# A change to a kernel

A Trainium2 kernel in raw Bass. Each change is traced through the code before it is run; then its result is given, and at the end why.

## The inputs

From the reference program:

~~~python
D_MODEL = 1024
BATCH = 1
SEQ = 512
DEPTH = 1
SSM_CH = 16
D_SSM = 512
SSM_GROUPS = D_SSM // SSM_CH
SSM_STATE = 64
N_HEADS = 8
HEAD_DIM = 64
D_ATTN = N_HEADS * HEAD_DIM
D_MIX = D_SSM + D_ATTN
IDX_HEADS = 8
IDX_DIM = 64
TOPK_MAX = 256
Q_BLOCK = 128
D_FF = 2816
CONV_W = 3
ROPE_THETA = 10000.0
EPS = 1e-6
D_IN_PROJ = D_SSM + 3 * D_ATTN + IDX_HEADS * IDX_DIM + IDX_DIM + IDX_HEADS
kernel_name = "hymba_s5_dsa_convffn_adaln"
~~~

The reference program's inputs, by name, type and shape:

~~~text
x: float32 [1, 512, 1024]
c: float32 [1, 1024]
positions: int32 [1, 512]
w_ada: float32 [1, 1024, 6144]
b_ada: float32 [1, 6144]
norm_mix: float32 [1, 1024]
w_in: float32 [1, 1024, 2632]
ssm_log_dt: float32 [1, 32]
ssm_a_re: float32 [1, 32, 64]
ssm_a_im: float32 [1, 32, 64]
ssm_b_re: float32 [1, 32, 64, 16]
ssm_b_im: float32 [1, 32, 64, 16]
ssm_c_re: float32 [1, 32, 16, 64]
ssm_c_im: float32 [1, 32, 16, 64]
ssm_d: float32 [1, 512]
ssm_w_glu: float32 [1, 512, 512]
ssm_b_glu: float32 [1, 512]
q_norm: float32 [1, 64]
k_norm: float32 [1, 64]
out_norm_ssm: float32 [1, 512]
out_norm_attn: float32 [1, 512]
w_out: float32 [1, 1024, 1024]
norm_ffn: float32 [1, 1024]
w_up: float32 [1, 1024, 5632]
conv_w: float32 [1, 3, 5632]
conv_b: float32 [1, 5632]
w_down: float32 [1, 2816, 1024]
~~~

## The kernel

This version passes the check below. Parts that the changes do not touch are left out, as marked.

~~~python
import math
from contextlib import ExitStack
import numpy as np
import concourse.bass as bass
from concourse import mybir
F32 = mybir.dt.float32
F32R = mybir.dt.float32r
I32 = mybir.dt.int32
ALU = mybir.AluOpType
ACT = mybir.ActivationFunctionType
AX = mybir.AxisListType.X
P = 128
SEQ, D_MODEL = 512, 1024
TT, KD = SEQ // P, D_MODEL // P
HEADS, HD = 8, 64
HALF = HD // 2
CH, GROUPS, STATE = 16, 32, 64
GP = GROUPS // 2
GH = GP // 2
NG = 2 * GH
CHUNK = 8
NCH = SEQ // CHUNK
# ... lines 23 to 46 left out
U_TAIL, U_QI, U_U, U_K, U_Q, U_V, U_GLU, U_OUT = 0, 1, 3, 5, 7, 9, 11, 12
U_UP = U_OUT + 4
U_DOWN = U_UP + 2 * UPS
# ... lines 50 to 59 stand in the diff
          ssm_b_im, ssm_c_re, ssm_c_im, ssm_d, ssm_w_glu, ssm_b_glu, q_norm, k_norm, out_norm_ssm,
          out_norm_attn, w_out, norm_ffn, w_up, conv_w, conv_b, w_down, inv_freq, out):
    u_dram = nc.dram_tensor("u_dram", (SEQ, 512), F32, kind="Internal").ap()
    y_dram = nc.dram_tensor("y_dram", (SEQ, 512), F32, kind="Internal").ap()
    lag_dram = nc.dram_tensor("lag_dram", (CH, GROUPS, 2 * CHUNK - 1, CH), F32, kind="Internal").ap()
    with ExitStack() as ctx:
        def sb(name, shape, dt=F32, stack=ctx):
# ... lines 67 to 69 left out
        bank = [ctx.enter_context(nc.psum_tensor(f"bank{i}", [P, 512], F32)) for i in range(8)]
# ... lines 71 to 74 left out
        ident = sb("ident", [P, P])
# ... lines 76 to 88 left out
        s5_mem = sb("s5_mem", [P, 8192])
        mixer = ExitStack()
        arena = sb("arena", [P, ARENA], stack=mixer)
        def cut(a, *shape):
            n = math.prod(shape)
            assert a + n <= ARENA
            v = arena[:, a:a + n]
            names = "abcd"[:len(shape)]
            if len(shape) == 1:
                return v
            return v.rearrange(f"p ({' '.join(names)}) -> p {' '.join(names)}",
                               **{k: s for k, s in zip(names, shape)})
        KEYS = [P * (t + 1) for t in range(TT)]
        KEYS_AT = [sum(KEYS[:t]) for t in range(TT)]
        q_t, k_t = cut(0, 4, SEQ), cut(2048, 4, SEQ)
        v_tok = cut(4096, TT, 512)
        y_attn, y_ssm = cut(6144, TT, 512), cut(8192, TT, 512)
        pre, rot = cut(12800, TT, 512), cut(14848, TT, 512)
        tmp = cut(16896, 512)
        relu = cut(17408, 2, 512)
        score = [cut(19880 + KEYS_AT[t], KEYS[t]) for t in range(TT)]
        bias = [cut(21160, P)] + score[1:]
        rope = cut(22440, 6, TT, HD)
# ... lines 112 to 118 stand in the diff
        ada_first_acc = cut(16384, 4, 512)
        ada_next = [cut(0, KD, 512), cut(6144, KD, 512)]
        ada_next_acc = cut(23976, 2, 512)
        ada_late = [cut(0, KD, 512), cut(12032, KD, 512)]
        gate2_w = [cut(7168, KD, 512), cut(3072, KD, 512)]
        ada_late_acc = [cut(20480 + 512 * i, 512) for i in range(4)]
        gate2_acc = [cut(25512, 512), cut(25000, 512)]
        logit = cut(10240, LOGITS, 512)
        prob, prob_t = cut(14336, 2, 512), cut(15360, 2, 512)
        lag_w = [cut(16384, 2, GH, CHUNK + 1, CH), cut(12032, 2, GH, CHUNK + 1, CH)]
        turn = cut(8192, 2, GP, NCH)
        s5_b, s5_c = cut(21288, 2, GP, CH), cut(21800, 2, GP, CH)
        power = cut(19072, 2, CHUNK + 1, GP)
        power_back = cut(19360, 2, CHUNK, GP)
        s5_bb = cut(22440, 2, GP, CH)
        s5_p = cut(18688, 24, GP)
        scan_r = cut(23336, GH, NCH)
        s5_v = [s5_mem[:, a:a + 2048].rearrange("p (g r n) -> p g r n", g=GH, r=2) for a in (0, 2048)]
# ... lines 137 to 149 stand in the diff
        chunk_in = chunk_rows.rearrange("c (i n) -> c i n", i=CHUNK)
        group_in = xh[NCH:2 * NCH, :, :].rearrange("c a n -> c (a n)").rearrange("c (g m) -> c g m", g=GROUPS)
        x_tok = cut(16384, TT, D_MODEL)
        h_t = xh[:].rearrange("p t n -> p (t n)").rearrange("p (k s) -> p k s", k=KD)
        h_sq, h_sq_sum = cut(16384, KD, 512), cut(23552, 512)
        out_tok = s5_mem[:, 0:TT * D_MODEL].rearrange("p (t n) -> p t n", t=TT)
        rstd_diag = cut(25000, TT, P)
# ... lines 157 to 178 left out
        work = stat[:, 256:384]
# ... lines 180 to 188 left out
        S = {n: sem(n) for n in (
# ... lines 190 to 192 left out
            "ada_acc_ready", "ada_acc_pool", "mod_ready", "mod1_ready", "x_t_ready", "x_t_read", "act_in_ready",
            "raw_loaded0", "raw_loaded1", "hi_ready", "lo_ready", "weights_used",
            "tail_read", "tail_t", "tail_t_read", "proj_ready", "proj_read", "rot_ready", "turned_ready", "turned_read", "u_stored",
# ... lines 196 to 202 stand in the diff
            "y_loaded", "gelu_ready", "g_t", "g_t_read", "glu_in", "glu_mm", "tanh_z", "glu_read", "y_ssm_ready",
            "ss_y_ready", "yn_ready", "mix_t", "mix_t_read", "mix_in", "out_mm", "h_ready", "ss_h_ready",
            "hn_ready", "h_t", "h_t_read", "mlp_in", "up_mm", "tap_ready", "conv_read", "conv_ready",
            "gelu_up", "ff32_ready", "ff_hi_ready", "ff_lo_ready", "down_mm", "down_scaled", "down_t",
            "sum_ready", "stored", "dve_chain", "act_chain", "pool_chain", "d_loaded", "x_again", "b_rows_loaded",
# ... lines 208 to 211 left out
        def source_of_v(E, link, half, scratch):
            gs = slice(GH * half, GH * (half + 1))
            vt, t1 = s5_vt[half], scratch.rearrange("p (g j h) -> p g j h", g=GH, j=CHUNK)
            br, bi = (s5_bb[:, i, gs].unsqueeze(2).broadcast_to([P, GH, CHUNK, CH]) for i in range(2))
            pr, pi = (power_back[:, i, :, gs].rearrange("p j g -> p g j").unsqueeze(3).broadcast_to(
# ... lines 217 to 225 left out
        def _(sp):
            def load(dst, src, s):
                sp.dma_start(dst, src).then_inc(S[s], 16)
            def unit(n, dst, src):
                if n >= 2:
                    sp.wait_ge(S["lo_ready"], n - 1)
                sp.dma_start(dst, src).then_inc(S[f"raw_loaded{n % 2}"], 16)
# ... lines 233 to 237 left out
            load(inv_bc, inv_freq[0].partition_broadcast(P), "bc_loaded")
            load(gq_bc, q_norm[0].partition_broadcast(P), "bc_loaded")
            load(gk_bc, k_norm[0].partition_broadcast(P), "bc_loaded")
            rows = lambda v, n: v.rearrange("(a p) -> a p", a=n)
            load(vec_rows[0:48, 0, :], rows(b_ada[0], 48), "rows_loaded")
            load(vec_rows[48:56, 0, :], rows(norm_mix[0], KD), "rows_loaded")
            load(vec_rows[56:64, 0, :], rows(norm_ffn[0], KD), "rows_loaded")
            load(vec_rows[64:68, 0, :], rows(out_norm_ssm[0], 4), "rows_loaded")
            load(vec_rows[68:72, 0, :], rows(out_norm_attn[0], 4), "rows_loaded")
            load(vec_rows[0:88, 1, :], conv_w[0, 0:2, :].rearrange("j (a p) -> (j a) p", p=P), "rows_loaded")
            load(vec_rows[0:44, 2, :], rows(conv_w[0, 2, :], 44), "rows_loaded")
            load(vec_rows[44:88, 2, :], rows(conv_b[0], 44), "rows_loaded")
            load(vec_rows[0:GP, 3, :], ssm_a_re[0].rearrange("(g q) p -> g (q p)", q=2), "rows_loaded")
# ... lines 251 to 257 stand in the diff
            sp.wait_ge(S["zero_ready"], 1)
            for i in range(2):
                sp.dma_start(lag_dram[:, NG * i:NG * (i + 1), 0:CHUNK - 1, :],
                             s5_mem[0:CH, 0:NG * (CHUNK - 1) * CH].rearrange("p (g l h) -> p g l h", g=NG, l=CHUNK - 1)
# ... lines 262 to 264 left out
            def later_ada(first, last):
                for n in range(first, last):
                    if n < 2:
                        sp.wait_ge(S["mod_ready"], 1)
                        dst = ada_next[n]
                    elif n < 6:
                        sp.wait_ge(*((S["y_attn_ready"], TT) if n < 4 else (S["ada_used"], n - 1)))
                        dst = ada_late[n % 2]
                    else:
                        sp.wait_ge(S["ada_used"], 6)
                        sp.wait_ge(S["mix_t"], KD)
# ... lines 276 to 279 left out
            for n0 in (U_QI, U_U, U_K, U_Q, U_V):
# ... lines 281 to 284 left out
                if n0 == U_QI:
                    sp.wait_ge(S["x_t_ready"], KD)
                    for i, (bsrc, csrc) in enumerate(((ssm_b_re, ssm_c_re), (ssm_b_im, ssm_c_im))):
                        for q in range(2):
                            load(c_rows[:, i, :, q, :], csrc[0].rearrange("(a g) h p -> (g h) a p", a=4), "c_rows_loaded")
                        load(s5_b[:, i], bsrc[0].rearrange("(g q) p h -> (q p) g h", q=2), "s5_loaded")
                if n0 == U_K:
                    for t in range(TT):
                        sp.wait_ge(S["proj_read"], 4 + t + 1)
                        sp.dma_start(u_dram[t * P:(t + 1) * P, :], v_tok[:, t, :]).then_inc(S["u_stored"], 16)
# ... lines 295 to 298 left out
            sp.wait_ge(S["c_t"], 1)
            sp.wait_ge(S["u_stored"], 16 * TT)
# ... lines 301 to 318 stand in the diff
            later_ada(2, 4)
            for n in range(2, 4):
# ... lines 321 to 323 left out
            with sp.Fori(0, UPS) as j:
                for kh in range(2):
                    sp.wait_ge(S["lo_ready"], j * 2 + (U_UP + kh - 1))
                    for s in range(2):
                        sp.dma_start(w_raw[:, (U_UP + kh) % 2, :].rearrange("p (k s n) -> p k s n", k=4, s=2)[:, :, s, :],
                                     w_up_k[:, 4 * kh:4 * kh + 4, s, bass.ds(j * 256, 256)]
                                     ).then_inc(S[f"raw_loaded{(U_UP + kh) % 2}"], 16)
            with sp.Fori(0, FT // 2 - 1, 2) as j:
                for i in range(2):
                    sp.wait_ge(S["lo_ready"], j + (U_DOWN + i - 1))
# ... lines 334 to 337 left out
            sp.wait_ge(S["lo_ready"], UNITS - 2)
# ... lines 339 to 342 left out
            for n in range(4):
                sp.wait_ge(S["sum_ready"], 2 * n + 2)
                sp.dma_start(out[0].rearrange("(a p) n -> p a n", p=P)[:, :, 256 * n:256 * n + 256],
                             out_tok[:, :, 256 * n:256 * n + 256]).then_inc(S["stored"], 16)
            sp.wait_ge(S["stored"], 64)
# ... lines 348 to 353 left out
        def _(pool):
            G = nc.gpsimd
            chain = [0]
            def link(ins):
                chain[0] += 1
                ins.then_inc(S["pool_chain"], 1)
                pool.wait_ge(S["pool_chain"], chain[0])
            def lo(slot, width=UNIT):
                nc.gpsimd.tensor_tensor(w_lo[:, slot, 0:width], w_raw[:, slot, 0:width],
                                        w_hi[:, slot, 0:width].bitcast(F32), ALU.subtract).then_inc(S["lo_ready"], 1)
# ... lines 364 to 367 left out
            nc.gpsimd.memset(s5_mem[:, 0:2048], 0.0).then_inc(S["zero_ready"], 1)
# ... lines 369 to 378 left out
            def future(t):
                pool.wait_ge(S["relu_used"], HEADS * t)
# ... lines 381 to 383 left out
            def weigh_lags(half):
                gs = slice(GH * half, GH * (half + 1))
# ... lines 386 to 399 left out
                G.tensor_scalar(o_i, o_i, -1.0, None, ALU.mult).then_inc(S["lag_w_ready"], 1)
            def turn_step(n):
# ... lines 402 to 422 left out
                if 2 * n == NCH:
                    ins.then_inc(S["turn_ready"], 1)
# ... lines 425 to 427 left out
            def sum_squares(m):
# ... lines 429 to 431 left out
                elif m > 1:
# ... lines 433 to 435 left out
                    else:
                        ins.then_inc(S["sq_summed"], 1)
            for n in range(U_UP + 2):
# ... lines 439 to 448 left out
                        turn_step(2 ** i)
                if n == U_OUT:
# ... lines 451 to 457 stand in the diff
                for i in range(2):
                    pool.wait_ge(S["hi_ready"], j + (U_UP + i + 1))
# ... lines 460 to 463 left out
        def _(act):
            chain = [0]
            def link(ins):
                chain[0] += 1
                ins.then_inc(S["act_chain"], 1)
                act.wait_ge(S["act_chain"], chain[0])
# ... lines 470 to 499 left out
            def results(nth, n_last, dst, width=512, before=None):
                for t in range(TT):
# ... lines 502 to 507 left out
                    nc.scalar.activation(dst[:, t, 0:width], bank[t][:, 0:width], ACT.Copy).then_inc(S["proj_read"], 1)
# ... lines 509 to 516 left out
            def squares(which):
                for t in range(TT):
                    n = 4 * which + t
                    act.wait_ge(S["proj_read"], 4 * (2 + which) + t + 1)
# ... lines 521 to 524 left out
            nc.scalar.activation(tail_t, bank[6][0:TAIL, :], ACT.Copy).then_inc(S["tail_read"], 1)
# ... lines 526 to 538 left out
            for r in range(2):
                for q in range(2):
                    hp = slice(64 * q, 64 * q + 64)
                    nc.scalar.activation(s5_c[hp, r],
                                         bank[5 + r][hp, :].rearrange("p (g q h) -> p g q h", g=GP, q=2)[:, :, q, :],
                                         ACT.Copy).then_inc(S["c_t_read"], 1)
            act.wait_ge(S["turned_ready"], 1)
            nc.scalar.activation(ki_hi[:], bank[4][:], ACT.Copy).then_inc(S["index_hi_ready"], 1)
            for t in range(TT):
                act.wait_ge(S["turned_ready"], t + 2)
                nc.scalar.activation(qi_hi[:, :, t * P:(t + 1) * P],
                                     bank[4 + (t + 1) % 2][:].rearrange("p (g t) -> p g t", g=4), ACT.Copy
                                     ).then_inc(S["index_hi_ready"], 1)
# ... lines 552 to 572 left out
            act.wait_ge(S["u_loaded"], 16)
            for i in range(2):
                gs = slice(NG * i, NG * (i + 1))
                nc.scalar.activation(
                    group_in[:, gs, :].rearrange("c g (i h) -> c g i h", i=CHUNK),
                    chunk_in.rearrange("c i (g h) -> c g i h", g=GROUPS)[:, gs], ACT.Copy).then_inc(S["u_grouped"], 1)
            def s5(stage, half, part):
                if stage == "x":
                    for k in (2 * half, 2 * half + 1):
                        act.wait_ge(S["x_turned"], k + 1)
                        if k == 0:
# ... lines 584 to 619 stand in the diff
                act.wait_ge(S["logit_ready"], i + 1)
                if i >= 2:
                    act.wait_ge(S["prob_turned"], i - 1)
# ... lines 623 to 625 left out
                if i in S5_AT:
                    s5(*S5_AT[i])
# ... lines 628 to 630 left out
            for k in range(4):
# ... lines 632 to 634 left out
                nc.scalar.activation(up32[:, k % 2, :], bank[k][:], ACT.Copy).then_inc(S["g_t_read"], 1)
            for t in range(TT):
                act.wait_ge(S["y_attn_ready"], t + 1)
# ... lines 638 to 670 left out
            for k in range(KD):
                act.wait_ge(S["hn_ready"], k + 1)
                nc.scalar.activation(act_hi[:, k, :], up32[:, k % 2, :], ACT.Identity, bias=shift2[:, k:k + 1]
                                     ).then_inc(S["hn_hi_ready"], 1)
            act.wait_ge(S["mlp_in"], KD)
            def hi_ahead(j, kh):
                act.wait_ge(S[f"raw_loaded{kh}"], j * 32 + (raw_count(U_UP + kh) + 32))
                act.wait_ge(S["weights_used"], j * 2 + (U_UP + kh + 1))
                nc.scalar.activation(w_hi[:, kh, :], w_raw[:, kh, :], ACT.Copy).then_inc(S["hi_ready"], 1)
            with act.Fori(0, UPS) as j:
# ... lines 681 to 696 left out
                for q in range(2):
                    act.wait_ge(S["ff32_ready"], j * 2 + (q + 1))
                    nc.scalar.activation(ff_hi[:, bass.ds(j * 2 + q, 1), :].rearrange("p a t -> p (a t)"),
                                         up32[:, q, :], ACT.Copy).then_inc(S["ff_hi_ready"], 1)
            for n in range(U_DOWN + 2, UNITS):
                hi(n)
            for n in range(KD):
                act.wait_ge(S["down_t"], n + 1)
                nc.scalar.activation(out_tok[:, :, n * P:(n + 1) * P], bank[n][:].rearrange("p (t d) -> p t d", t=TT),
                                     ACT.Copy).then_inc(S["sum_ready"], 1)
        @block.vector
        def _(dve):
            V = nc.vector
            count = {}
            def link(ins, s="dve_chain"):
                count[s] = count.get(s, 0) + 1
                ins.then_inc(S[s], 1)
                dve.wait_ge(S[s], count[s])
            def signal(ins, s):
                count[s] = count.get(s, 0) + 1
                ins.then_inc(S[s], 1)
# ... lines 718 to 751 left out
            V.tensor_copy(vec_rows[32:32 + GP, 3, :].rearrange("g (q p) -> g q p", q=2),
                          dt_rows[32:32 + GP, :].unsqueeze(2).broadcast_to([GP, 2, 64])).then_inc(S["dt_spread"], 1)
# ... lines 754 to 882 left out
            for t in range(TT):
                dve.wait_ge(S["proj_read"], t + 1)
# ... lines 885 to 887 left out
            dve.wait_ge(S["index_hi_ready"], 1)
            signal(V.tensor_tensor(ki_lo[:], bank[4][:], ki_hi[:].bitcast(F32), ALU.subtract), "turned_read")
            for t in range(TT):
                ts = slice(t * P, (t + 1) * P)
                dve.wait_ge(S["index_hi_ready"], t + 2)
# ... lines 893 to 948 left out
            def turned_probs(i):
# ... lines 950 to 953 left out
                signal(V.tensor_copy(prob_t[:, i % 2, 0:KEYS[t]], bank[2 + i % 2][:, 0:KEYS[t]]), "prob_t_ready")
            def heads_out(t):
                dve.wait_ge(S["pv_done"], HEADS * (t + 1))
                w = slice(HEADS * t, HEADS * (t + 1))
                link(V.reciprocal(rinv[:, w], psum_p[:, w]))
                signal(V.tensor_tensor(y_attn[:, t, :].rearrange("p (h d) -> p h d", h=HEADS),
                                       bank[4 + t % 2][:].rearrange("p (h d) -> p h d", h=HEADS),
                                       rinv[:, w].unsqueeze(2).broadcast_to([P, HEADS, HD]), ALU.mult), "y_attn_ready")
            def by_channel(v, n=GP):
                return v.unsqueeze(2).broadcast_to([P, n, CH])
# ... lines 964 to 979 stand in the diff
                er, ei = flat(turn[:, 0, gs]), flat(turn[:, 1, gs])
# ... lines 981 to 987 stand in the diff
                    V.tensor_tensor(t1, si, ei, ALU.mult)
                    V.tensor_tensor(zi, si, er, ALU.mult)
                    link(V.tensor_tensor(t2, sr, ei, ALU.mult), "state_read")
                    V.tensor_tensor(zr, zr, t1, ALU.add)
                    link(V.tensor_tensor(zi, zi, t2, ALU.subtract))
                    return
                if part == 1:
                    link(V.tensor_copy(scan_r, r8[:, gs].unsqueeze(2).broadcast_to([P, GH, NCH])))
# ... lines 996 to 998 left out
                    link(V.tensor_tensor_scan(t2, fr, zi, 0.0, ALU.mult, ALU.add))
                    return
# ... lines 1001 to 1015 stand in the diff
                    logits(i)
                if i >= 1:
                    turned_probs(i - 1)
                    if i % HEADS == 0 and i // HEADS >= 2:
                        heads_out(i // HEADS - 2)
                if i < 8:
                    top_k(2, 2 * i, 2 * i + 2)
                elif i < 24:
                    top_k(3, i - 8, i - 7)
# ... lines 1025 to 1031 stand in the diff
            for k in range(4):
                dve.wait_ge(S["g_t_read"], k + 1)
                link(V.tensor_copy(act_hi[:, k, :], up32[:, k % 2, :]))
                signal(V.tensor_tensor(act_lo[:, k, :], up32[:, k % 2, :], act_hi[:, k, :].bitcast(F32), ALU.subtract),
                       "glu_in")
            def norm_y(w, y, scale):
                ws = slice(4 * w, 4 * w + 4)
                link(V.tensor_scalar(ss_y[:, ws], ss_y[:, ws], scale * scale / 512, EPS, ALU.mult, ALU.add))
                rsqrt(rstd_y[:, ws], ss_y[:, ws], work[:, 0:4])
                if scale != 1:
                    link(V.tensor_scalar(rstd_y[:, ws], rstd_y[:, ws], scale, None, ALU.mult))
                for t in range(TT):
                    signal(V.tensor_scalar(y[:, t, :], y[:, t, :], rstd_y[:, 4 * w + t:4 * w + t + 1], None, ALU.mult),
# ... lines 1045 to 1071 left out
            dve.wait_ge(S["ss_h_mm"], 1)
# ... lines 1073 to 1078 left out
            for k in range(KD):
# ... lines 1080 to 1087 left out
                dve.wait_ge(S["hn_hi_ready"], k + 1)
# ... lines 1089 to 1091 left out
            with dve.Fori(0, UPS) as j:
# ... lines 1093 to 1107 left out
                for q in range(2):
                    dve.wait_ge(S["ff_hi_ready"], j * 2 + (q + 1))
                    V.tensor_tensor(ff_lo[:, bass.ds(j * 2 + q, 1), :].rearrange("p a t -> p (a t)"), up32[:, q, :],
                                    ff_hi[:, bass.ds(j * 2 + q, 1), :].rearrange("p a t -> p (a t)").bitcast(F32),
                                    ALU.subtract).then_inc(S["ff_lo_ready"], 1)
# ... lines 1113 to 1120 left out
        def _(pe):
            T = nc.tensor
# ... lines 1123 to 1175 left out
            def project(n0, nth, banks=0, out_sem="proj_ready", free=None, between={}):
                for kh in range(2):
                    n = n0 + kh
                    pe.wait_ge(S["lo_ready"], n + 1)
                    wh, wl = unit_view(w_hi, n, 4, 512), unit_view(w_lo, n, 4, 512)
                    for t in range(TT):
                        ts = slice(t * P, (t + 1) * P)
                        if kh == 0 and free is not None:
                            pe.wait_ge(S[free], 4 * (nth - 1) + t + 1)
                        for i in range(4):
                            k = 4 * kh + i
                            ins = mm3(bank[banks + t][:], act_hi[:, k, ts], act_lo[:, k, ts], wh[:, i, :], wl[:, i, :],
                                      k == 0, k == KD - 1)
                        if t == TT - 1:
                            ins.then_inc(S["weights_used"], 1)
                        elif kh == 1:
                            ins.then_inc(S[out_sem], 1)
                        if (kh, t) in between:
                            between[kh, t]()
            turned = [0]
            def turn_heads(rot_before):
                for t in range(TT):
                    pe.wait_ge(S["rot_ready"], rot_before + t + 1)
                    pe.wait_ge(S["turned_read"], max(turned[0] - 1, 1))
                    for g in range(4):
                        ins = flip(bank[4 + turned[0] % 2][:, g * P:(g + 1) * P], rot[:, t, g * P:(g + 1) * P])
                    ins.then_inc(S["turned_ready"], 1)
# ... lines 1203 to 1215 stand in the diff
                for a in range(4):
                    ins = flip(bank[5 + r][:, P * a:P * (a + 1)], c_rows[:, r, a].rearrange("p q n -> p (q n)"))
            ins.then_inc(S["c_t"], 1)
# ... lines 1219 to 1221 left out
            pe.wait_ge(S["ada_sums_read"], 1)
            for i in range((TT - 1) * HEADS):
                t, h = 1 + i // HEADS, i % HEADS
                if i >= 2:
                    pe.wait_ge(S["relu_ready"], i - 1)
                hp = slice(64 * (h % 2), 64 * (h % 2) + 64)
                ts, ks = slice(t * P, (t + 1) * P), slice(0, KEYS[t])
# ... lines 1229 to 1234 left out
            pe.wait_ge(S["proj_read"], 20)
            pe.wait_ge(S["turned_read"], 13)
            def logits(i):
                t, h = i // HEADS, i % HEADS
                hp = slice(64 * (h % 2), 64 * (h % 2) + 64)
                if i >= 2:
                    pe.wait_ge(S["logit_ready"], i - 1)
                T.matmul(bank[i % 2][:, 0:KEYS[t]], q_t[hp, h // 2, t * P:(t + 1) * P], k_t[hp, h // 2, 0:KEYS[t]],
                         start=True, stop=True).then_inc(S["logit_mm"], 1)
            def turn_probs(i):
                t = i // HEADS
# ... lines 1246 to 1251 left out
            def values(i):
                t, h = i // HEADS, i % HEADS
                pe.wait_ge(S["prob_t_ready"], i + 1)
                if h == 0 and t >= 2:
                    pe.wait_ge(S["y_attn_ready"], t - 1)
                for s in range(t + 1):
# ... lines 1258 to 1265 stand in the diff
                    pe.wait_ge(S["x_again"], 16 * TT)
# ... lines 1267 to 1273 stand in the diff
                        ins.then_inc(S["x_turned"], 1)
                    return
                if stage == "V":
                    if part:
                        pe.wait_ge(S["v_ready"], b0 + 2)
# ... lines 1279 to 1308 stand in the diff
                        if g % 8 == 7:
                            ins.then_inc(S["u_t"], 1)
                elif stage == "states":
                    pe.wait_ge(S["u_t_read"], 2 * half + 2)
                    for g in range(NG):
                        hp = slice(64 * (g % 2), 64 * (g % 2) + 64)
                        for r in range(2):
# ... lines 1316 to 1336 stand in the diff
                    logits(i)
                if 1 <= i <= ATT_UNITS:
# ... lines 1339 to 1341 left out
                if i in S5_AT:
                    s5(*S5_AT[i])
            pe.wait_ge(S["prob_t_ready"], ATT_UNITS)
            pe.wait_ge(S["y_attn_ready"], TT)
# ... lines 1346 to 1352 left out
            pe.wait_ge(S["x_turned_read"], KD)
# ... lines 1354 to 1390 left out
            pe.wait_ge(S["sq_summed"], 1)
# ... lines 1392 to 1396 left out
            ins.then_inc(S["ss_h_mm"], 1)
# ... lines 1398 to 1435 left out
            def down(slot, k0, first, last, dyn):
                wh = w_hi[:, slot, :].rearrange("p (k n) -> p k n", k=2)
                wl = w_lo[:, slot, :].rearrange("p (k n) -> p k n", k=2)
                for i in range(2):
# ... lines 1440 to 1444 left out
                    for n in (4, 5, 6, 0, 1, 2, 3, 7) if first else range(KD):
                        if first and i == 0 and n == 7:
                            pe.wait_ge(S["gate2_ready"], 1)
# ... lines 1448 to 1490 left out
~~~

## The check

Each version is built for the chip and then run in the instruction-level simulator with its race detector on. The run must end, and the outputs must be finite and agree with the reference within bounds. A version can fail by a data race, a semaphore race, a deadlock, NaN or inf, wrong values, a read of memory that it has not written, or a refusal by the build. The simulator fills memory that was never written with NaN and refuses most reads of bytes that still belong to an earlier tile.

## Change 1, to the kernel above

~~~diff
--- before.py
+++ after.py
@@ -50,10 +50,9 @@
 UNITS = U_DOWN + FT // 2
 COLS = {U_U: 0, U_Q: 512, U_K: 1024, U_V: 1536, U_QI: 2048}
 ATT_UNITS = TT * HEADS
-S5_AT = {2: ("V", 0, 0), 3: ("V", 0, 1), 5: ("lags", 0, 0), 6: ("lags", 0, 1), 7: ("u", 0, 0), 8: ("states", 0, 0),
-         12: ("y", 0, 0), 13: ("y", 0, 1), 14: ("V", 1, 0), 15: ("V", 1, 1), 16: ("lags", 1, 0), 17: ("lags", 1, 1),
-         18: ("u", 1, 0), 19: ("states", 1, 0), 23: ("y", 1, 0), 24: ("y", 1, 1),
-         27: ("x", 0, 0), 28: ("x", 1, 0), 29: ("x", 2, 0), 30: ("x", 3, 0)}
+S5_AT = {2: ("V", 0, 0), 3: ("V", 0, 1), 4: ("u", 0, 0), 5: ("states", 0, 0), 7: ("lags", 0, 0), 11: ("y", 0, 0),
+         14: ("V", 1, 0), 15: ("V", 1, 1), 16: ("u", 1, 0), 17: ("states", 1, 0), 18: ("lags", 1, 0), 22: ("y", 1, 0),
+         24: ("x", 0, 0), 25: ("x", 1, 0), 26: ("x", 2, 0), 27: ("x", 3, 0)}
 MIX_ORDER = (4, 5, 6, 7, 0, 1, 2, 3)
 LOGITS = 3
 def layer(nc, x, c, positions, w_ada, b_ada, norm_mix, w_in, ssm_log_dt, ssm_a_re, ssm_a_im, ssm_b_re,
@@ -112,7 +111,7 @@
         vec_rows = cut(18432, 4, P)
         tail_t = cut(17408, 512)[0:TAIL]
         ki_w = cut(19616, TT, TAIL)
-        d_bc = cut(25000, 512)[0:CH]
+        d_eye = cut(25000, GP, CH)[0:2 * CH]
         b_glu_row = cut(25512, 512)[0:1]
         square_at = [up32[:].rearrange("p a n -> p (a n)"), cut(18944, D_MODEL)]
         ada_first = cut(0, 4, KD, 512)
@@ -137,13 +136,12 @@
         s5_vt = [s5_mem[:, a:a + 2048].rearrange("p (r g j h) -> p r g j h", r=2, g=GH, j=CHUNK) for a in (2048, 0)]
         s5_m = [s5_mem[:, a:a + 2048].rearrange("p (g n) -> p g n", g=NG) for a in (2048, 0)]
         s5_u = s5_mem[:, 4096:5120].rearrange("p (g n) -> p g n", g=NG)
-        s5_z = s5_mem[:, 5120:6144].rearrange("p (r n) -> p r n", r=2)
-        lags = s5_mem[0:CH, 4096:6144].rearrange("p (g l h) -> p g l h", g=NG, l=CHUNK)
-        def lags_of(i):
-            return lags.rearrange("p (b c q) l h -> p b q c l h", b=2, q=2)[:, i // 2, i % 2]
+        s5_z = cut(21288, 2, 512)
+        lags = [s5_mem[0:2 * CH, a:a + 1024].rearrange("p (g l h) -> p g l h", g=GH, l=CHUNK) for a in (0, 2048)]
         c_rows = xh[:, 0:2, :].rearrange("p t n -> p (t n)")[:, 0:1024].rearrange(
             "p (r a q n) -> p r a q n", r=2, a=4, q=2)
-        s5_x = s5_mem[:, 6144:7168].rearrange("p (r g n) -> p r g n", r=2, g=GH)
+        s5_x = s5_mem[:, 5120:7168].rearrange("p (r g q c) -> p r g q c", r=2, g=GH, q=2)
+        bb_diag = cut(23976, 2, GP, 2 * CH)
         s5_t = s5_mem[:, 7168:8192].rearrange("p (r n) -> p r n", r=2)
         square_to = [logit[:, i] for i in range(2)]
         chunk_rows = xh[0:NCH, :, :].rearrange("c a n -> c (a n)")
@@ -196,7 +194,7 @@
             "ada_next_loaded0", "ada_next_loaded1", "ada_used", "ada_sum_ready", "ada_sum_read",
             "ss_qk_ready", "sq_used", "score_mm", "relu_ready", "relu_used", "future_set",
             "bias_ready", "logit_mm", "logit_ready", "prob_ready", "prob_turned", "prob_t_ready", "pv_done",
-            "pv_read", "y_attn_ready", "u_loaded", "u_grouped", "s5_loaded", "c_rows_loaded", "lag_w_ready", "turn_ready", "ada_sums_read", "gate2_ready", "index_hi_ready", "x_turned", "x_turned_read", "sq_summed", "hn_hi_ready", "ss_h_mm",
+            "pv_read", "y_attn_ready", "u_loaded", "u_grouped", "s5_loaded", "c_rows_loaded", "lag_w_ready", "turn_ready", "ada_sums_read", "gate2_ready", "bb_ready", "index_hi_ready", "x_turned", "x_turned_read", "sq_summed", "hn_hi_ready", "ss_h_mm",
             "rstd_diag_ready", "rstd_spread", "c_t", "c_t_read", "s5_angle", "s5_sin", "s5_params",
             "vt_ready", "v_t", "v_ready", "lag_mm", "lags_ready", "lags_stored", "zeros_stored", "m_loaded",
             "zero_ready", "lag_d_added", "u_t", "u_t_read", "state_mm", "state_read", "s5_state", "y_mm", "y_read", "y_stored",
@@ -251,7 +249,9 @@
             load(vec_rows[GP:2 * GP, 3, :], ssm_a_im[0].rearrange("(g q) p -> g (q p)", q=2), "rows_loaded")
             load(dt_rows[32:32 + GP, :], ssm_log_dt[0].rearrange("(g q) -> g q", q=2), "rows_loaded")
             load(b_glu_row, ssm_b_glu, "b_rows_loaded")
-            load(d_bc, ssm_d[0].partition_broadcast(CH), "d_loaded")
+            for q in range(2):
+                load(d_eye[CH * q:CH * q + CH], ssm_d[0].rearrange("(g q h) -> q g h", q=2, h=CH)[q].partition_broadcast(CH),
+                     "d_loaded")
             wa = w_ada[0].rearrange("(p k) n -> p k n", k=KD)
             for i in range(4):
                 load(ada_first[:, i], wa[:, :, i * 512:(i + 1) * 512], f"ada_first_loaded{i}")
@@ -301,18 +301,20 @@
             load(chunk_rows, u_dram.rearrange("(c i) n -> c (i n)", i=CHUNK), "u_loaded")
             sp.wait_ge(S["zeros_stored"], 32)
             for half in range(2):
-                sp.wait_ge(S["lag_d_added"], 4 * half + 4)
+                sp.wait_ge(S["lag_d_added"], 2 * half + 2)
                 gs = slice(NG * half, NG * (half + 1))
-                sp.dma_start(lag_dram[:, gs, CHUNK - 1:, :], lags).then_inc(S["lags_stored"], 16)
-                sp.wait_ge(S["lags_stored"], 16 * (half + 1))
+                for q in range(2):
+                    sp.dma_start(lag_dram[:, gs].rearrange("c (g q) l h -> c q g l h", q=2)[:, q, :, CHUNK - 1:, :],
+                                 lags[half][CH * q:CH * q + CH]).then_inc(S["lags_stored"], 16)
+                sp.wait_ge(S["lags_stored"], 32 * (half + 1))
                 sp.wait_ge(S["v_ready"], 4 * half + 4)
                 for j in range(CHUNK):
                     load(s5_m[half][CH * j:CH * (j + 1)].rearrange("p g (l h) -> p g l h", l=CHUNK),
                          lag_dram[:, gs, CHUNK - 1 - j:2 * CHUNK - 1 - j, :], "m_loaded")
-            sp.wait_ge(S["y_mm"], 8)
+            sp.wait_ge(S["y_mm"], 4)
             for t in range(TT):
                 load(x_tok[:, t, :], x[0, t * P:(t + 1) * P, :], "x_again")
-            sp.wait_ge(S["y_read"], 8)
+            sp.wait_ge(S["y_read"], 4)
             sp.dma_start(y_dram.rearrange("(c i) n -> c (i n)", i=CHUNK), chunk_rows).then_inc(S["y_stored"], 16)
             sp.wait_ge(S["y_stored"], 16)
             load(y_ssm, y_dram.rearrange("(a p) n -> p a n", p=P), "y_loaded")
@@ -451,7 +453,7 @@
                     pool.wait_ge(S["turned_ready"], 13)
                     for half in range(2):
                         weigh_lags(half)
-                    pool.wait_ge(S["state_mm"], 1)
+                    pool.wait_ge(S["lags_stored"], 32)
                     pool.wait_ge(S["vt_ready"], 1)
                     source_of_v(G, link, 1, up32[:].rearrange("p a n -> p (a n)"))
             with pool.Fori(2, 2 * UPS + 10, 2) as j:
@@ -584,36 +586,34 @@
                             act.wait_ge(S["y_stored"], 16)
                         nc.scalar.activation(h_t[:, k, :], bank[6 + k % 2][:], ACT.Copy).then_inc(S["x_turned_read"], 1)
                     return
-                for i in (2 * part, 2 * part + 1):
-                    src = bank[6 + i % 2]
+                for b in range(2):
+                    i = 2 * part + b
+                    src = bank[6 + b]
                     if stage == "V":
                         act.wait_ge(S["v_t"], 4 * half + i + 1)
                         if i == 0:
                             act.wait_ge(S["zeros_stored"], 32)
                             if half:
-                                act.wait_ge(S["y_mm"], 4)
+                                act.wait_ge(S["y_mm"], 2)
                         nc.scalar.activation(s5_v[half][:, 2 * i:2 * i + 2],
                                              src[:].rearrange("p (g r n) -> p g r n", g=2, r=2), ACT.Copy
                                              ).then_inc(S["v_ready"], 1)
-                    elif stage == "lags":
-                        act.wait_ge(S["lag_mm"], 4 * half + i + 1)
-                        if i == 0 and half:
-                            act.wait_ge(S["y_mm"], 4)
-                        nc.scalar.activation(lags_of(i), src[0:CH, :].rearrange("p (g l h) -> p g l h", g=4, l=CHUNK),
-                                             ACT.Copy).then_inc(S["lags_ready"], 1)
                     elif stage == "u":
                         act.wait_ge(S["u_t"], 2 * half + i + 1)
-                        if i == 0:
-                            act.wait_ge(S["lags_stored"], 16 * (half + 1))
                         nc.scalar.activation(s5_u[:, 8 * i:8 * i + 8], src[:].rearrange("p (g n) -> p g n", g=8),
                                              ACT.Copy).then_inc(S["u_t_read"], 1)
+                    elif stage == "lags":
+                        act.wait_ge(S["lag_mm"], 2 * half + i + 1)
+                        nc.scalar.activation(lags[half][:, 4 * i:4 * i + 4],
+                                             src[0:2 * CH, :].rearrange("p (g l h) -> p g l h", g=4, l=CHUNK),
+                                             ACT.Copy).then_inc(S["lags_ready"], 1)
                     elif stage == "y":
-                        act.wait_ge(S["y_mm"], 4 * half + i + 1)
-                        for c in range(4):
-                            g = NG * half + 8 * (i // 2) + 2 * c + i % 2
+                        act.wait_ge(S["y_mm"], 2 * half + i + 1)
+                        g = GH * half + 4 * i
+                        for q in range(2):
                             ins = nc.scalar.activation(
-                                chunk_in[:, :, g * CH:(g + 1) * CH],
-                                src[0:NCH, c * P:(c + 1) * P].rearrange("c (i h) -> c i h", i=CHUNK), ACT.Copy)
+                                chunk_in.rearrange("c i (g q h) -> c q g i h", q=2, h=CH)[:, q, g:g + 4],
+                                src[NCH * q:NCH * (q + 1), :].rearrange("c (g i h) -> c g i h", g=4, i=CHUNK), ACT.Copy)
                         ins.then_inc(S["y_read"], 1)
             for i in range(ATT_UNITS):
                 t = i // HEADS
@@ -964,16 +964,22 @@
             dve.wait_ge(S["s5_loaded"], 32)
             t1, t2 = (cut(a, GP, CH) for a in (22952, 23208))
             cmul(s5_bb[:, 0], s5_bb[:, 1], s5_b[:, 0], s5_b[:, 1], by_channel(cf_r), by_channel(cf_i), t1, t2)
-            d_eye = d_bc.rearrange("p (g h) -> p g h", g=GROUPS)
-            dve.wait_ge(S["d_loaded"], 16)
+            dve.wait_ge(S["d_loaded"], 32)
             dve.wait_ge(S["ident_ready"], 1)
-            link(V.tensor_tensor(d_eye, d_eye, ident[0:CH, 0:CH].unsqueeze(1).broadcast_to([CH, GROUPS, CH]), ALU.mult))
-            def add_d(half, part):
-                d = d_eye[:, NG * half:NG * (half + 1), :].rearrange("p (b c q) h -> p b q c h", b=2, q=2)
-                for i in (2 * part, 2 * part + 1):
-                    dve.wait_ge(S["lags_ready"], 4 * half + i + 1)
-                    signal(V.tensor_tensor(lags_of(i)[:, :, 0, :], lags_of(i)[:, :, 0, :], d[:, i // 2, i % 2],
-                                           ALU.add), "lag_d_added")
+            mask = work[0:2 * CH, 0:CH]
+            link(V.tensor_tensor(mask, ident[0:2 * CH, 0:CH], ident[0:2 * CH, CH:2 * CH], ALU.add))
+            link(V.tensor_tensor(d_eye, d_eye, mask.unsqueeze(1).broadcast_to([2 * CH, GP, CH]), ALU.mult))
+            link(V.memset(bb_diag, 0.0))
+            for q in range(2):
+                hp = slice(64 * q, 64 * q + 64)
+                ins = V.tensor_copy(bb_diag[hp, :, :, CH * q:CH * q + CH], s5_bb[hp])
+            signal(ins, "bb_ready")
+            def add_d(half):
+                for i in range(2):
+                    dve.wait_ge(S["lags_ready"], 2 * half + i + 1)
+                    g = 4 * i
+                    signal(V.tensor_tensor(lags[half][:, g:g + 4, 0, :], lags[half][:, g:g + 4, 0, :],
+                                           d_eye[:, GH * half + g:GH * half + g + 4, :], ALU.add), "lag_d_added")
             def scan(half, part):
                 gs = slice(GH * half, GH * (half + 1))
                 flat = lambda v: v.rearrange("p g c -> p (g c)")
@@ -981,7 +987,7 @@
                 zr, zi = s5_z[:, 0, :], s5_z[:, 1, :]
                 t1, t2 = s5_t[:, 0, :], s5_t[:, 1, :]
                 if part == 0:
-                    dve.wait_ge(S["turn_ready"], 1)
+                    dve.wait_ge(S["lag_w_ready"], 2)
                     dve.wait_ge(S["state_mm"], half + 1)
                     sr, si = bank[6][:], bank[7][:]
                     V.tensor_tensor(zr, sr, er, ALU.mult)
@@ -1001,15 +1007,18 @@
                 a, b = (v.rearrange("p (g c) -> p g c", g=GH)[:, :, 0:NCH - 1] for v in (t1, t2))
                 e1, e2 = turn[:, 0, gs, 0:NCH - 1], turn[:, 1, gs, 0:NCH - 1]
                 z1, z2 = (v.rearrange("p (g c) -> p g c", g=GH)[:, :, 0:NCH - 1] for v in (zr, zi))
-                V.memset(s5_x[:, :, :, 0:1], 0.0)
-                V.tensor_tensor(s5_x[:, 0, :, 1:NCH], a, e1, ALU.mult)
                 V.tensor_tensor(z1, b, e2, ALU.mult)
-                V.tensor_tensor(s5_x[:, 1, :, 1:NCH], a, e2, ALU.mult)
                 link(V.tensor_tensor(z2, b, e1, ALU.mult))
-                V.tensor_tensor(s5_x[:, 0, :, 1:NCH], s5_x[:, 0, :, 1:NCH], z1, ALU.subtract)
-                link(V.tensor_tensor(s5_x[:, 1, :, 1:NCH], s5_x[:, 1, :, 1:NCH], z2, ALU.add), "s5_state")
+                link(V.tensor_tensor(b, a, e2, ALU.mult))
+                link(V.tensor_tensor(a, a, e1, ALU.mult))
+                for q in range(2):
+                    hp = slice(64 * q, 64 * q + 64)
+                    V.tensor_tensor(s5_x[hp, 0, :, q, 1:NCH], a[hp], z1[hp], ALU.subtract)
+                    ins = V.tensor_tensor(s5_x[hp, 1, :, q, 1:NCH], b[hp], z2[hp], ALU.add)
+                link(ins, "s5_state")
             dve.wait_ge(S["weights_used"], U_V + 2)
             source_of_v(V, link, 0, s5_mem[:, 7168:8192])
+            link(V.memset(s5_mem[:, 5120:7168], 0.0))
             dve.wait_ge(S["turn_ready"], 1)
             for i in range(ATT_UNITS + 1):
                 if i < ATT_UNITS:
@@ -1025,7 +1034,7 @@
                 for back in (1, 2, 3):
                     stage, half, part = S5_AT.get(i - back, ("none", 0, 0))
                     if stage == "lags" and back == 1:
-                        add_d(half, part)
+                        add_d(half)
                     elif stage == "states":
                         scan(half, back - 1)
             heads_out(TT - 1)
@@ -1203,13 +1212,13 @@
                     turned[0] += 1
             tail()
             project(U_QI, 0, between={(0, 0): turn_tail, (0, 3): lambda: later_ada(0), (1, 3): lambda: later_ada(1)})
+            project(U_U, 1, free="proj_read")
             pe.wait_ge(S["rot_ready"], 1)
             pe.wait_ge(S["mod1_ready"], 1)
             for t in range(TT):
                 ins = flip(bank[4][:, t * P:(t + 1) * P], rot[:, 0, t * P:(t + 1) * P])
             ins.then_inc(S["turned_ready"], 1)
             turned[0] = 1
-            project(U_U, 1, free="proj_read")
             pe.wait_ge(S["c_rows_loaded"], 64)
             pe.wait_ge(S["tail_t_read"], 1)
             for r in range(2):
@@ -1258,8 +1267,6 @@
                     ins = T.matmul(bank[4 + t % 2][:, h * HD:(h + 1) * HD], prob_t[:, i % 2, s * P:(s + 1) * P],
                                    v_tok[:, s, h * HD:(h + 1) * HD], start=(s == 0), stop=(s == t))
                 ins.then_inc(S["pv_done"], 1)
-            def group_place(g, n):
-                return bank[6 + g % 2][0:n, (g % 8 // 2) * P:(g % 8 // 2 + 1) * P]
             def s5(stage, half, part):
                 b0 = 4 * half
                 if stage == "x":
@@ -1267,7 +1274,7 @@
                     if half:
                         pe.wait_ge(S["x_turned_read"], 2 * half)
                     else:
-                        pe.wait_ge(S["y_read"], 8)
+                        pe.wait_ge(S["y_read"], 4)
                     for k in (2 * half, 2 * half + 1):
                         for t in range(TT):
                             ins = flip(bank[6 + k % 2][:, t * P:(t + 1) * P], x_tok[:, t, k * P:(k + 1) * P])
@@ -1279,30 +1286,16 @@
                     else:
                         pe.wait_ge(S["vt_ready"], half + 1)
                         if half:
-                            pe.wait_ge(S["y_read"], 4)
+                            pe.wait_ge(S["y_read"], 2)
                     for g in range(4 * part, 4 * part + 4):
                         for r in range(2):
                             ins = flip(bank[6 + g % 4 // 2][:, ((g % 2) * 2 + r) * P:((g % 2) * 2 + r + 1) * P],
                                        s5_vt[half][:, r, g].rearrange("p j h -> p (j h)"))
                         if g % 2:
                             ins.then_inc(S["v_t"], 1)
-                elif stage == "lags":
-                    if part:
-                        pe.wait_ge(S["lags_ready"], b0 + 2)
-                    else:
-                        pe.wait_ge(S["lag_w_ready"], half + 1)
-                        pe.wait_ge(S["v_ready"], b0 + 4)
-                    for g in range(8 * part, 8 * part + 8):
-                        hp = slice(64 * (g % 2), 64 * (g % 2) + 64)
-                        for r in range(2):
-                            ins = T.matmul(group_place(g, CH), s5_bb[hp, r, GH * half + g // 2, :],
-                                           lag_w[half][hp, r, g // 2, 0:CHUNK, :].rearrange("p l h -> p (l h)"),
-                                           start=(r == 0), stop=(r == 1))
-                        if g % 8 >= 6:
-                            ins.then_inc(S["lag_mm"], 1)
                 elif stage == "u":
                     pe.wait_ge(S["u_grouped"], 2)
-                    pe.wait_ge(S["lags_ready"], b0 + 4)
+                    pe.wait_ge(S["v_ready"], b0 + 4)
                     for g in range(NG):
                         ins = flip(bank[6 + g // 8][:, (g % 8) * NCH:(g % 8 + 1) * NCH], group_in[:, NG * half + g, :],
                                    NCH, NCH)
@@ -1316,21 +1309,32 @@
                             ins = T.matmul(bank[6 + r][hp, (g // 2) * NCH:(g // 2 + 1) * NCH],
                                            s5_v[half][:, g // 2, r, hp], s5_u[:, g, :], start=True, stop=True)
                     ins.then_inc(S["state_mm"], 1)
+                elif stage == "lags":
+                    pe.wait_ge(S["lag_w_ready"], half + 1)
+                    pe.wait_ge(S["bb_ready"], 1)
+                    pe.wait_ge(S["state_read"], half + 1)
+                    for g in range(GH):
+                        for r in range(2):
+                            ins = T.matmul(bank[6 + g // 4][0:2 * CH, (g % 4) * P:(g % 4 + 1) * P],
+                                           bb_diag[:, r, GH * half + g, :],
+                                           lag_w[half][:, r, g, 0:CHUNK, :].rearrange("p l h -> p (l h)"),
+                                           start=(r == 0), stop=(r == 1))
+                        if g % 4 == 3:
+                            ins.then_inc(S["lag_mm"], 1)
                 else:
-                    if part:
-                        pe.wait_ge(S["y_read"], b0 + 2)
-                    else:
-                        pe.wait_ge(S["state_read"], half + 1)
-                        pe.wait_ge(S["m_loaded"], 16 * CHUNK * (half + 1))
-                        pe.wait_ge(S["s5_state"], half + 1)
-                    for g in range(8 * part, 8 * part + 8):
-                        hp = slice(64 * (g % 2), 64 * (g % 2) + 64)
-                        T.matmul(group_place(g, NCH), s5_u[:, g, :], s5_m[half][:, g, :], start=True, stop=False)
+                    pe.wait_ge(S["lags_ready"], 2 * half + 2)
+                    pe.wait_ge(S["m_loaded"], 16 * CHUNK * (half + 1))
+                    pe.wait_ge(S["s5_state"], half + 1)
+                    for g in range(GH):
+                        o = bank[6 + g // 4][:, (g % 4) * P:(g % 4 + 1) * P]
+                        for q in range(2):
+                            T.matmul(o[NCH * q:NCH * (q + 1)], s5_u[:, 2 * g + q, :], s5_m[half][:, 2 * g + q, :],
+                                     start=True, stop=False)
                         for r in range(2):
-                            ins = T.matmul(group_place(g, NCH), s5_x[hp, r, g // 2, :],
-                                           lag_w[half][hp, r, g // 2, 1:, :].rearrange("p l h -> p (l h)"),
+                            ins = T.matmul(o, s5_x[:, r, g].rearrange("p q c -> p (q c)"),
+                                           lag_w[half][:, r, g, 1:, :].rearrange("p l h -> p (l h)"),
                                            start=False, stop=(r == 1))
-                        if g % 8 >= 6:
+                        if g % 4 == 3:
                             ins.then_inc(S["y_mm"], 1)
             for i in range(ATT_UNITS + 2):
                 if i < ATT_UNITS:
~~~

### Trace

1. Hunks in order.
 - `S5_AT`: stages lose their second parts (except "V"). "u"/"states" now precede "lags"; "y" half 1 moves from 23/24 to 22; "x" from 27..30 to 24..27.
 - `d_eye`: arena 25000..25256, partitions 0..31.
 - `s5_z`: arena 21288..22312. `lags`: two buffers in `s5_mem` at 0 and 2048, partitions 0..31. `s5_x`: 5120..7168. `bb_diag`: arena 23976..25000.
 - Semaphore `bb_ready` is added.
 - SP: two `d_loaded` loads, `lag_d_added` 2/4, two lag stores per half, `y_mm` 4, `y_read` 4.
 - Pool: `source_of_v` waits `lags_stored` 32 instead of `state_mm` 1.
 - ACT: new "lags" and "y" evacuations of banks 6, 7.
 - DVE: mask, `bb_diag`, `add_d(half)`, `scan` with block-diagonal `s5_x`, and a memset of 5120..7168.
 - PE: `project(U_U, ...)` before the key flip; "lags" and "y" as paired-group matmuls.

2. Counts. "lags": `g % 4 == 3` over GH=8 gives 2 `lag_mm` per half. ACT takes i=0,1 and gives 2 `lags_ready`; `add_d` gives 2 `lag_d_added`; SP waits 2, then 4. "y": 2 `y_mm` and 2 `y_read` per half; the waits 2 and 4 agree. `lags_stored`: 32 per half, and SP waits 32 before half 1 stores, so Pool's 32 means both half 0 stores landed. `d_loaded`: 2×16 = 32. All agree.

3. Does `lags[0]` (0..1024) hit the live `s5_v[0]` (0..2048)? PE "lags" waits `state_read` 1, which DVE raises after `state_mm` 1, so all state matmuls have read `s5_v[0]`. ACT writes after `lag_mm`. Pool then overwrites with `s5_vt[1]` only after `lags_stored` 32. `lags[1]` over `s5_v[1]` follows the same chain with `state_read` 2. ACT writes `s5_v[1]` over `s5_m[0]` after `y_mm` 2. Closed.

4. `s5_z` lies on `s5_b` (21288..21800) and `s5_c` (21800..22312). `s5_b` is read by DVE's own `cmul` earlier. `s5_c` is consumed by `weigh_lags`, and scan now waits `lag_w_ready` 2. `bias[0]` ends at 21288. Closed.

5. `bb_diag` lies exactly on `ada_next_acc`. PE's `later_ada(0)` and `later_ada(1)` run inside `project(U_QI)`. DVE passes `index_hi_ready` first, which ACT raises after `turned_ready`, issued on PE after that projection; the Trainium skill's tensor engine page says matmuls complete in program order. `rope` ends at 23976. Closed on the printed lines.

6. Values. `bb_diag[hp, ..., CH*q:CH*q+CH]` makes row 16q+h depend only on half q; [128,32] by [128,128] gives bank rows 0..31. The mask is `ident[r,0:16] + ident[r,16:32]`, one at r mod 16, so `d_eye` is diagonal per q. In `s5_x`, partitions `hp` fill only column block q. The rest, column 0 included, is zero from the memset, and half 1 rewrites the same places. WAR on `s5_x`: scan half 1 follows `state_mm` 2, later on PE than "y" half 0. Correct.

7. PSUM flags in "y". For each g, q=0 starts on partitions 0..63 and q=1 on 64..127: separate quadrants. Two full-width accumulations follow before the next g starts. The PSUM page says a starting matmul clears bits, not data, across the bank on its quadrants; earlier groups in the bank are complete by then. Bank reuse: "u" waits `v_ready`, "states" `u_t_read`, "lags" `state_read`, "y" `lags_ready`, "x" `y_read` 4. Closed.

8. The key flip moved after U_U: could it deadlock? ACT's `turned_ready` 1 wait already stands after its `c_t_read` copies, which need `c_t`, issued after U_U. Pool's and DVE's early waits are left out; nothing printed shows a cycle.

9. Now the earlier `y_mm` 4: what does the `x_again` load overwrite? `x_tok = cut(16384, TT, D_MODEL)` covers 16384..20480; tile t=3 is 19456..20480. `score[2]` starts at 19880 + KEYS_AT[2] = 19880 + 384 = 20264 and runs to 20648, and `bias = [cut(21160, P)] + score[1:]` makes it `bias[2]`. The overlap is 20264..20480, 216 columns.

10. When is `bias[2]` read? Query tile 2 is units 16..23. PE `logits(i)` is one matmul with start and stop both true, so the bias is added when the bank is evacuated. DVE's loop calls `logits(i)`; its body is left out, but the bias varies by key, so ACT's per-partition bias cannot carry it, and GPSIMD cannot read PSUM. DVE units 22 and 23 therefore read `bias[2]`.

11. Order before the change: the last `y_mm` came from "y" part 1 at PE unit 24, after `y_read` b0+2. ACT raised that in unit 23 after `act.wait_ge(S["logit_ready"], i + 1)` = 24, so DVE had finished units 0..23 and `bias[2]` was dead.

12. Order after: PE unit 22 runs `logits(22)` after `logit_ready` 21, then "y" half 1 after `lags_ready` 4, `m_loaded` 256, `s5_state` 2. "states" is at 17, so DVE raises `s5_state` 2 at unit 20 (back = 3). No wait there covers `logit_ready` 24. PE issues `logits(23)` only in the next trip, after the last `y_mm`. DVE's unit 23 thus reads `bias[2]` after that matmul, while SP passes `sp.wait_ge(S["y_mm"], 4)` and issues all four loads with no further wait. The t=3 DMA writes 20264..20480 with nothing ordering it against DVE's read at unit 23; unit 22 may be unordered too.

13. Does anything else delay the load? Between that wait and the loads only `for t in range(TT)` stands. The `y_read` 4 wait comes after the loads. Not closed.

14. Remaining: the ACT "y" copy reads partitions 64q and writes 0..63 with three free dims, regular in shape. The `lag_dram` store shapes [16,8,8,16] agree on both sides.

15. Weighing: counts, block-diagonal algebra and buffer reuse in `s5_mem` hold. The fault met first is the unordered x reload into `bias[2]`: the missing order exists on every schedule, since unit 23 follows the "y" matmuls on PE. Corrupted logits could also follow, but the race detector should speak first. The forecast is a data race; the remaining doubt is the unseen body of DVE's `logits`.

Verdict before the run: it fails with a data race (chance of passing: 10 in 100).

### Result

The version failed with a data race.

~~~text
RaceCondition: Single-core race (core 0)
WRITE(arena) without proper synchronization with prior op READ(arena) which is DVE instruction #603, but this WRITE is only synchronized with DVE instructions through #595. The current op is SDMA packets on HWDGE queue of SP (qSPDynamicHW) engines 0,1,2,3,4,5,6,7,8,9,10,11,12,13,14,15 (#79 on engine 0).
Prior Instruction I-2384 : DVE TENSOR_TENSOR_REDUCE_ADD_MIN wait:S[prob_ready]>=21 out=[dt.float32@arena_set+11264:[[26024, 128], [1, 384]], dt.float32@stat_set+167:[[640, 128], [1, 1]]] in=[dt.float32@bank1_set:[[512, 128], [1, 384]], dt.float32@arena_set+20264:[[26024, 128], [1, 384]], 300000000000000000000000000000000000000, dt.float32@stat_set+231:[[640, 128], [1, 1]]] isa_opcode=174 verify=True op_name=TENSOR_TENSOR_REDUCE_ADD_MIN rd1_en=True subdim=0 shape=CustomDveShape.TTSS imm2=0.0 row=1 perf_max=0 stateful=False 
Current Instruction I-161 :  SP DMACopy out=[dt.float32@arena_set+19456:[[26024, 128], [1, 1024]]] in=[dt.float32@in_x_set+393216:[[1024, 128], [1, 1024]]] queue=qSPDynamicHW mode=Copy oob_is_err=True cce_op=AluOpType.bypass single_packet=False ant_dge_precooked=True  update:S[x_again]+=16
~~~

## Trying a fix

Step 12 of the trace found it: the write at arena 19456 is its t=3 load, the read at 20264 its `bias[2]` read. Bank1, slot 11264 and `prob_ready` 21 fit unit 23; only DVE #595 is ordered, not #603. The load needs `logit_ready` 24.

~~~diff
--- before.py
+++ after.py
@@ -313,4 +313,5 @@
                          lag_dram[:, gs, CHUNK - 1 - j:2 * CHUNK - 1 - j, :], "m_loaded")
             sp.wait_ge(S["y_mm"], 4)
+            sp.wait_ge(S["logit_ready"], 3 * HEADS)
             for t in range(TT):
                 load(x_tok[:, t, :], x[0, t * P:(t + 1) * P, :], "x_again")
~~~

Count 24 follows DVE's last read of `bias[2]`, the order that the old `y` part 1 had through ACT. `bias[3]` starts at 20648, past the loads' end at 20480. No deadlock shows: unit 23 needs nothing from the reload, and PE first waits for `x_again` in trip 24, after `logits(24)`. The risk left is a second fault behind the first, such as a left-out reader or wrong values. Chance of passing: 84 in 100.

The patched version passed the check.

The run bears out the cause: with the wait the race is gone, and no second fault shows; the patched version was not run on a chip. The patch cures the fault and keeps the change whole. It also holds back tiles 0 to 2, which end at 19456, below `bias[2]`; a wait at `t == 3` alone would keep their overlap, untested. That count 24 follows the read rests on the left-out body of `logits`, though PE's reuse of the banks needs it.

## Why change 1 failed

A DMA may overwrite overlaid bytes that another engine reads only behind waits that cover that engine's last read, and `y_mm` 4 orders the load after DVE's work through #595 only, which leaves out the logits of unit 23. Before the change, ACT's wait for `logit_ready` in trip 23 stood ahead of the last "y" matmuls. The Trainium skill's DMA page says semaphore waits happen on the issuing sequencer, so nothing on a chip holds the copy back; x values could enter the logits (not run).

The trace in hindsight. The forecast was right. Steps 9, 11, 12 and 13 decided it, and they hold. Step 10 inferred the DVE bias read from a left-out `logits` body; the message confirms it. Step 4 leaned on the left-out body of `weigh_lags`, and step 8 on left-out early waits; the patched version's pass supports both for the simulator. Step 12's doubt about unit 22 is not settled by the message, but the patched version's wait covers that unit as well.

To carry over. When a change moves a stage earlier in an interleaved loop, take each load released by that stage's semaphore and check that every reader of the overlaid bytes, other pipelines' included, is still ordered before that load, by that release or by another wait.
